# A change to a kernel

A Trainium2 kernel in raw Bass. Each change is traced through the code before it is run; then its result is given, and at the end why.

## The inputs

From the reference program:

~~~python
D_MODEL = 1024
BATCH = 1
SEQ = 256
DEPTH = 1
DEC_BATCH = 8
DEC_SEQ = 1
PAST_LEN = 2048
PAGE_SIZE = 128
N_META = 16
CONV_WIDTH = 31
D_CONV = D_MODEL
N_RET_HEADS = 4
RET_DK = D_MODEL // N_RET_HEADS
RET_DV = 2 * RET_DK
D_QK = N_RET_HEADS * RET_DK
D_V = N_RET_HEADS * RET_DV
CHUNK = 128
ROPE_BASE = 10000.0
N_GROUPS = 4
EXPERTS_PER_GROUP = 4
N_EXPERTS = N_GROUPS * EXPERTS_PER_GROUP
TOP_K_INNER = 2
D_EXPERT = D_MODEL // 2
EPS = 1e-6
D_IN = 2 * D_CONV + 2 * D_QK + 2 * D_V + 2 * D_MODEL
kernel_name = 'hybrid_conv_retention_hmoe_step'
_drawn_inputs = setup_inputs
def setup_inputs(seed: int = 0) -> dict:
    key = jax.random.key(seed)
    ks = jax.random.split(key, 32)
    def nrm(k, shape, scale):
        return jax.random.normal(k, shape, jnp.float32) * scale
    L = DEPTH
    return {
        'x_prompt': nrm(ks[0], (BATCH, SEQ, D_MODEL), 1.0),
        'x_sample': nrm(ks[1], (DEC_BATCH, DEC_SEQ, D_MODEL), 1.0),
        'state_ret': nrm(ks[2], (L, DEC_BATCH, N_RET_HEADS, RET_DK, RET_DV), 0.5),
        'state_conv': nrm(ks[3], (L, DEC_BATCH, CONV_WIDTH - 1, D_CONV), 0.5),
        'meta_tokens': nrm(ks[4], (N_META, D_MODEL), 1.0),
        'norm_mix_g': 1.0 + nrm(ks[5], (L, D_MODEL), 0.02),
        'w_in': nrm(ks[6], (L, D_MODEL, D_IN), D_MODEL ** -0.5),
        'b_gates': nrm(ks[7], (L, 2 * D_MODEL), 0.02),
        'conv_w': nrm(ks[8], (L, CONV_WIDTH, D_CONV), CONV_WIDTH ** -0.5),
        'conv_b': nrm(ks[9], (L, D_CONV), 0.02),
        'conv_ln_g': 1.0 + nrm(ks[10], (L, D_CONV), 0.02),
        'conv_ln_b': nrm(ks[11], (L, D_CONV), 0.02),
        'w_conv_out': nrm(ks[12], (L, D_CONV, D_MODEL), D_CONV ** -0.5),
        'ret_gn_g': 1.0 + nrm(ks[13], (L, D_V), 0.02),
        'w_ret_out': nrm(ks[14], (L, D_V, D_MODEL), D_V ** -0.5),
        'w_o': nrm(ks[15], (L, D_MODEL, D_MODEL), D_MODEL ** -0.5),
        'norm_ffn_g': 1.0 + nrm(ks[16], (L, D_MODEL), 0.02),
        'w_coarse': nrm(ks[17], (L, D_MODEL, N_GROUPS), D_MODEL ** -0.5),
        'b_coarse': nrm(ks[18], (L, N_GROUPS), 0.01),
        'w_fine': nrm(ks[19], (L, D_MODEL, N_EXPERTS), D_MODEL ** -0.5),
        'b_fine': nrm(ks[20], (L, N_EXPERTS), 0.01),
        'w_gate_e': nrm(ks[21], (L, N_EXPERTS, D_MODEL, D_EXPERT), D_MODEL ** -0.5),
        'w_up_e': nrm(ks[22], (L, N_EXPERTS, D_MODEL, D_EXPERT), D_MODEL ** -0.5),
        'w_down_e': nrm(ks[23], (L, N_EXPERTS, D_EXPERT, D_MODEL), D_EXPERT ** -0.5),
        'norm_final_g': 1.0 + nrm(ks[24], (D_MODEL,), 0.02),
    }
def setup_inputs(seed=0):
    import zlib
    import numpy as np
    out = dict(_drawn_inputs(seed))
    spreads = {}
    factors = {'b_gates': 8.0,
     'conv_ln_g': 19.187,
     'conv_ln_b': 18.75,
     'ret_gn_g': 21.54,
     'b_coarse': 22.365,
     'b_fine': 31.529,
     'norm_final_g': 7.822,
     'norm_ffn_g': 5.113}
    for name, (base, spread) in spreads.items():
        noise = np.random.default_rng([zlib.crc32(name.encode()), seed]).standard_normal(out[name].shape)
        drawn = base * np.exp(spread * noise) if base else spread * noise
        out[name] = __import__('jax').numpy.asarray(drawn.astype(out[name].dtype))
    for name, factor in factors.items():
        out[name] = (out[name] * factor).astype(out[name].dtype)
    return out
~~~

## The kernel

This version passes the check below. Parts that the changes do not touch are left out, as marked.

~~~python
import concourse.bass as bass
from concourse import mybir
from contextlib import ExitStack
import numpy as np
D = 1024
KT = D // 128
SEQ, NMETA, NSAMP = 256, 16, 8
TP = NMETA + SEQ
T = TP + NSAMP
TOKENS = [(0, 128), (128, 128), (256, T - 256)]
ARRIVAL = (0, 2, 1)
NH, DK, DV = 4, 256, 512
# ... lines 13 to 16 left out
NE, NG, DE = 16, 4, 512
# ... lines 18 to 20 left out
CAP = 128
N = T - NMETA
MT = [(0, 128), (128, 128), (256, N - 256)]
# ... lines 24 to 32 left out
PAR = {}
# ... lines 34 to 49 left out
def laid_out_vectors(inputs):
    A = {n: np.asarray(a) for n, a in inputs.items()}
# ... lines 52 to 63 left out
def laid_out_tokens(inputs):
    A = {n: np.asarray(inputs[n]) for n in ("meta_tokens", "x_prompt", "x_sample")}
# ... lines 66 to 82 left out
def constants():
# ... lines 84 to 87 left out
    half = DK // 2
# ... lines 89 to 97 left out
    for tt, (t0, n) in enumerate(TOKENS):
# ... lines 99 to 114 left out
NCM = NMIX // 2
# ... lines 116 to 121 left out
NCE = len(EXPERT_CHUNKS)
# ... lines 123 to 219 left out
    for tt in range(3):
# ... lines 221 to 264 left out
def build(nc, A, W, L, H2, YD, C, C2, O):
# ... lines 266 to 268 left out
    with ctx:
        def sb(name, shape, dt=f32):
            return ctx.enter_context(nc.sbuf_tensor(name, shape, dt))
        def sem(name):
            return ctx.enter_context(nc.semaphore(name))
# ... lines 274 to 288 left out
        rs2 = sb("rs2", [128, 3])
# ... lines 290 to 294 left out
        with ExitStack() as mx:
            def mo(sets):
# ... lines 297 to 304 left out
                mx.enter_context(nc.sbuf_tensor(f"hold_{s[0][0]}", [128, most // 4], f32))
# ... lines 306 to 317 left out
            u = mx.enter_context(nc.sbuf_tensor("u", [128, KT, UW], f32))
            csamp = mx.enter_context(nc.sbuf_tensor("csamp", [128, KT, NSAMP], f32))
            R6 = mo([[("qk", [128, 2, 2, T], f32)], [("gsq", [128, 4, T], f32)]])
            R7 = mo([[("rot", [128, 2, 2, T], f32)], [("S_five", [128, 2, DV], f32)]])
            S_out = mx.enter_context(nc.sbuf_tensor("S_out", [128, 2, DV], f32))
            qm = mx.enter_context(nc.sbuf_tensor("qm", [128, KT, NSAMP, NSAMP], f32))
            utok = S_out
        with ExitStack() as me:
            def mt(name, shape, dt=f32):
                return me.enter_context(nc.sbuf_tensor(name, shape, dt))
            def room(names, size):
                used = sum(-(-int(np.prod(t.shape[1:])) * 4 // 32) * 32 for t in names)
                assert used <= size, (used, size)
                if used < size:
                    mt(f"room_{names[0].name}", [128, (size - used) // 4])
            hs = KT * T * 4 * 2
            early = [mt("t_f", [128, 2, DE]), mt("sgm", [128, 2, DE]), mt("aT_hi", [128, 4, CAP], f32r),
                     mt("aT_lo", [128, 4, CAP], f32r), mt("lg", [128, 3, 20]),
                     mt("lg0", [128, 3, 20]), mt("rt", [128, 3, 64]), mt("o12", [128, 2, 3, NE]), mt("member", [128, 3, NE], f32r),
                     mt("prod", [128, 2, 3, NE]), mt("V_", [128, 2, 3, 2, NE], f32r), mt("posc", [128, 2, 3]), mt("most", [128, 2]), mt("A_", [128, 2, 3, CAP], f32r)]
            n_early = sum(-(-int(np.prod(t.shape[1:])) * 4 // 32) * 32 for t in early)
            t_f, sgm, aT_hi, aT_lo, lg, lg0, rt, o12, member, prod, V_, posc, most, A_ = early
            x_hi, x_lo = mt("x_hi", [128, 2, KT, CAP], f32r), mt("x_lo", [128, 2, KT, CAP], f32r)
            ring_hi, ring_lo = [None] * ES, [None] * ES
            ring_hi[3], ring_lo[3] = mt("ring_hi3", [128, 2048], f32r), mt("ring_lo3", [128, 2048], f32r)
            room(early + [x_hi, x_lo, ring_hi[3], ring_lo[3]], hs + ET * T * 4 * 2)
            for i in range(2):
                ring_hi[i], ring_lo[i] = mt(f"ring_hi{i}", [128, 2048], f32r), mt(f"ring_lo{i}", [128, 2048], f32r)
            Q = mt("Q", [128, 2, 3, CAP])
            room([ring_hi[0], ring_lo[0], ring_hi[1], ring_lo[1], Q], hs * 2)
            raw += [mt(f"raw{i}", [128, 2048]) for i in range(WS, RS)]
            xk = mt("xk", [128, 3, D])
# ... lines 350 to 362 stand in the diff
        for n, tt in enumerate((2, 0, 1)):
            yy[tt] = raw[raw_slot(NCM + YY_CHUNKS[n])][:, :].rearrange("p (c d) -> p c d", c=2)
        ring_hi[2], ring_lo[2] = w_hi[:, 1:3, :].rearrange("p a n -> p (a n)"), w_lo[:, 1:3, :].rearrange("p a n -> p (a n)")
        g_b, gf_b = Y[:, 0, :], xg[:, 0, :]
# ... lines 367 to 375 left out
        banks = [ctx.enter_context(nc.psum_tensor(f"bank{i}", [128, 512], f32)) for i in range(8)]
# ... lines 377 to 403 left out
        tile_ready = sem("tile_ready")
# ... lines 405 to 414 left out
        ssq_ready, std2_ready, wrg_ready, h2_ready, A_ready = (sem(n) for n in (
# ... lines 416 to 418 left out
        h2_out, mcon_in, g_in, zero_ready, count_ready = (sem(n) for n in ("h2_out", "mcon_in", "g_in", "zero_ready", "count_ready"))
# ... lines 420 to 432 left out
        def bank(name):
            return banks[TILE[name][0] % BANKS]
        def seen(e, name):
            e.wait_ge(tile_ready, TILE[name][0] + 1)
        def evacuated(e, name):
            _, f, k = TILE[name]
            if f == "F":
                e.wait_ge(fin_y, 3)
            else:
                e.wait_ge({"A": act_freed, "D": dve_freed, "K": klo_ready, "L": ylo_last}[f], k)
# ... lines 443 to 454 left out
        def chunk_done(e, k):
            s, expert, i = EXPERT_CHUNKS[k % NCE]
            if s == "d":
                seen(e, ("dn", expert, i, k // NCE))
# ... lines 459 to 486 left out
        def _(sp):
            for tt in ARRIVAL:
                t0, nt = TOKENS[tt]
                sp.dma_start(x_tok[0:nt, tt, :], L["tokens"][t0:t0 + nt]).then_inc(x_in[tt], 16)
            def load_weights(c):
                before = RAW_BEFORE[c]
                if before is None and c >= NCM:
                    sp.wait_ge(clo_ready, KT)
                elif before is not None:
                    if before < NCM:
                        sp.wait_ge(lo_ready, 2 * before + 2)
                    else:
                        sp.wait_ge(chunk_lo, before - NCM + 1)
                src = W[c if c < NCM else NCM + (c - NCM) % NCE]
                sp.dma_start(raw[raw_slot(c)][:, :], src).then_inc(raw_in[raw_slot(c)], 16)
# ... lines 502 to 508 stand in the diff
            def rows_back(rd):
                for i in range(2):
                    sp.wait_ge(y_out[i], scattered(rd + 1))
                for n, tt in enumerate((2, 0, 1)):
                    t0, nt = MT[tt]
                    sp.wait_ge(chunk_lo, NCE * rd + (YY_CHUNKS[n] + 1 if not rd else NCE))
                    sp.dma_start(yy[tt][0:nt, :, :], YD[2 * t0:2 * (t0 + nt), :].rearrange("(t c) d -> t c d", c=2)).then_inc(yy_in[tt], 16)
            rows_back(0)
            def more(r):
                sp.wait_ge(sum_done, 3 * r)
# ... lines 519 to 521 left out
            later_rounds(sp, fullest(sp), more)
            seen(sp, ("xp", NE - 1, 1, 0))
            sp.dma_start(gf_b, L["norm_final"]).then_inc(gf_in, 16)
            for n, tt in enumerate((2, 0, 1)):
                sp.wait_ge(fin_h, 2 * n + 2)
                if tt == 2:
                    sp.dma_start(O["y_sample"][:, 0, :], xk[0:8, 2, :]).then_inc(y_stored, 16)
                else:
                    sp.dma_start(O["y_prompt"][0, tt * 128:(tt + 1) * 128], xk[:, tt, :]).then_inc(y_stored, 16)
            sp.wait_ge(y_stored, 16 * 3)
            all_stored(sp)
            for i in range(2):
                sp.wait_ge(Sp_stored[i], 16 * NH)
        @block.gpsimd
        def _(pool):
# ... lines 537 to 540 left out
            def load(n):
                h, b = n // 8, n % 8
                src = A["state_ret"][0, b, h].rearrange("(t p) e -> p t e", p=128)
                pool.dma_start(state(n)[:, :, :], src).then_inc(S_in[n % SLOTS], 16)
# ... lines 545 to 578 left out
            pool.dma_start(g_b, L["norm_ffn"]).then_inc(g_in, 16)
# ... lines 580 to 592 left out
            def scatter(e, rd):
                evacuated(pool, ("dn", e, 1, rd))
                pool.indirect_dma_start(YD, bass.IndirectOffsetOnAxis(ap=idx[:, NE + e:NE + e + 1], axis=0), Y[:, e % 2, :], None,
# ... lines 596 to 616 left out
        def _(act):
# ... lines 618 to 636 left out
            def squares(half):
                for tt, (t0, nt) in enumerate(MT):
                    seen(act, ("xk", half, tt))
# ... lines 640 to 646 stand in the diff
            def scaled(n):
                act.wait_ge(S_in[n % SLOTS], 16 * (n // SLOTS + 1))
                v = state(n)[:, :, :].rearrange("p t e -> p (t e)")
                act.activation(v, v, ACT.Copy, scale=GAMMA[n // 8]).then_inc(S_scaled, 1)
# ... lines 651 to 655 left out
            for tt in ARRIVAL:
                nt = TOKENS[tt][1]
                act.wait_ge(x_in[tt], 16)
                link(act.activation(xs_tok[0:nt, tt, :], x_tok[0:nt, tt, :], ACT.Square, accum_out=ssq[0:nt, tt:tt + 1]))
                act.activation(std[0:nt, tt:tt + 1], ssq[0:nt, tt:tt + 1], ACT.Sqrt, scale=1.0 / D,
# ... lines 661 to 664 left out
            for f in range(KT):
                seen(act, ("xt", f))
                act.activation(h_hi[:, f, :], bank(("xt", f))[:, 0:T], ACT.Copy,
                               scale=par[:, PAR["norm_mix"] + f:PAR["norm_mix"] + f + 1]).then_inc(hhi_ready, 1)
# ... lines 669 to 673 left out
            for w in range(NMIX):
# ... lines 675 to 679 left out
                if w == LN_MEAN + 1:
                    all_stored(act)
                    for hf in range(2):
                        act.wait_ge(cdev_ready, hf + 1)
                        act.activation(ln_sq[:, 4 * hf:4 * hf + 4, OUT], conv[:, 4 * hf:4 * hf + 4, OUT], ACT.Square).then_inc(csq_ready, 1)
# ... lines 685 to 698 left out
                if s in ("q", "k"):
# ... lines 700 to 704 left out
                    free(act.activation(qk[:, p % 2, i % 2, cols], bank(("m", w))[:, cols], ACT.Copy,
                                        scale=1.0 if s == "q" else DK ** -0.5))
# ... lines 707 to 747 left out
                if STEP0 <= w < STEP0 + STEPS:
# ... lines 749 to 760 left out
                    if k < 16 and k % 4 == 0:
                        h = k // 4
                        for tt in range(2):
                            seen(act, ("kt", h, 0))
                            ins = act.activation(k_tok[:, tt, :], bank(("kt", h, 0))[:, tt * DK:tt * DK + DK], ACT.Copy,
                                                 scale=kdecay[:, tt, h:h + 1])
                        free(ins)
                        seen(act, ("kt", h, 1))
                        for q in (32, 0):
                            act.activation(k_two[q:q + 16, :], bank(("kt", h, 1))[0:16, 0:DK], ACT.Copy,
                                           scale=kdecay[0:16, 2, h:h + 1]).then_inc(khi_ready, 1)
# ... lines 772 to 794 left out
                    if k >= 6 and (k - 6) % 4 == 0 and k <= 18:
# ... lines 796 to 799 left out
                        act.activation(gsq[:, :, OUT], oT[:, 4 * h:4 * h + 4, OUT], ACT.Square).then_inc(osq_ready, 1)
# ... lines 801 to 806 left out
                    if k in (20, 21):
# ... lines 808 to 812 left out
                        free(act.activation(utok[0:PAD + NSAMP, q, :], bank(("ut", q))[0:PAD + NSAMP, :], ACT.Copy))
# ... lines 814 to 826 left out
                if w == LN_VAR:
                    seen(act, ("lv",))
                    free(act.activation(rstd[:, OUT], bank(("lv",))[:, OUT], ACT.Sqrt, bias=eps))
# ... lines 830 to 832 left out
                if LN_SIG <= w < LN_SIG + 4:
                    act.wait_ge(cz_ready, 1)
                    for f in range(2 * (w - LN_SIG), 2 * (w - LN_SIG) + 2):
                        g = par[:, PAR["ln_g"] + f:PAR["ln_g"] + f + 1]
                        b = par[:, PAR["ln_b"] + f:PAR["ln_b"] + f + 1]
                        act.activation(ln_sq[:, f, OUT], conv[:, f, OUT], ACT.Silu, scale=g, bias=b).then_inc(csig_ready, 1)
# ... lines 839 to 854 left out
            act.activation(rs2[:, :], rs2[:, :], ACT.Sqrt, scale=1.0 / D, bias=eps).then_inc(std2_ready, 1)
            act.activation(warm[:, 3:4], eps[0:1, :], ACT.Exp)
            act.wait_ge(ex_ready, 1)
            act.activation(rt[:, :, 0:4], rt[:, :, 0:4], ACT.Exp).then_inc(ex_ready, 1)
            act.wait_ge(d_ready, 1)
# ... lines 860 to 866 stand in the diff
                    seen(act, ("xp", e, hf, rd))
                    act.activation(x_hi[:, e % 2, 4 * hf:4 * hf + 4, :],
                                   bank(("xp", e, hf, rd))[:, :].rearrange("p (k c) -> p k c", k=4), ACT.Copy).then_inc(xhi_ready, 1)
            def experts_act(rd):
# ... lines 871 to 879 left out
                for e in range(NE + 1):
                    g = n_e + e
                    if e < NE:
                        for _ in range(2):
                            ahead()
# ... lines 885 to 891 stand in the diff
                            seen(act, ("dn", (e - 2) % NE, 1, rd if e > 1 else rd - 1))
                        act.activation(aT_hi[:, :, :], bank(("tr", e - 1, rd))[:, :].rearrange("p (k c) -> p k c", k=4),
                                       ACT.Copy).then_inc(aThi_ready, 1)
                    if e + 1 < NE:
                        x_parts(e + 1, rd)
                    if e < NE:
                        for _ in range(2):
                            ahead()
# ... lines 900 to 908 stand in the diff
                                               scale=w_s).then_inc(yhi_last, 1)
                                continue
                            if j == 0 and g >= 3:
                                act.wait_ge(y_out[(e - 1) % 2], 16 * ((g - 1) // 2 - (1 if rd else 0)))
                            seen(act, ("dn", e - 1, j, rd))
                            free(act.activation(Y[:, (e - 1) % 2, j * 512:(j + 1) * 512], y, ACT.Copy, scale=w_s))
# ... lines 915 to 921 left out
            for n, tt in enumerate((2, 0, 1)):
                nt = MT[tt][1]
                act.wait_ge(fin_y, n + 1)
                act.activation(yy[tt][0:nt, 0, :], xk[0:nt, tt, :], ACT.Square, accum_out=ssq2[0:nt, tt, 0:1]).then_inc(fin_ssq, 1)
                act.wait_ge(fin_ssq, n + 1)
                act.activation(rs2[0:nt, tt:tt + 1], ssq2[0:nt, tt, 0:1], ACT.Sqrt, scale=1.0 / D,
                               bias=eps[0:nt, :]).then_inc(fin_std, 1)
        @block.vector
        def _(dve):
# ... lines 931 to 935 left out
            def free(ins):
                ins.then_inc(dve_freed, 1)
# ... lines 938 to 944 left out
                dve.tensor_tensor(ring_view(ring_lo, k), raw[raw_slot(NCM + k)][:, :].rearrange("p (k n) -> p k n", k=4),
                                  ring_view(ring_hi, k).bitcast(f32), ALU.subtract).then_inc(chunk_lo, 1)
            def by_token(half):
# ... lines 948 to 953 stand in the diff
                    n //= 2
                    ins = dve.tensor_tensor(ln_sq[:, 0:n, OUT], src[:, 0:n, OUT], src[:, n:2 * n, OUT], ALU.add)
                    src = ln_sq
# ... lines 957 to 963 left out
            def conv_steps(k):
                for _ in range(k):
# ... lines 966 to 973 left out
                    out, src = conv[:, f, NMETA:TP], u[:, f, NMETA + t:t + TP]
                    if t == 0:
                        evacuated(dve, ("m", UNIT[("glu_a", f)]))
                        dve.tensor_scalar(out, src, w_t, par[:, PAR["conv_b"] + f:PAR["conv_b"] + f + 1],
                                          ALU.mult, ALU.add).then_inc(conv_step, 1)
                    else:
                        dve.wait_ge(conv_step, c - 1)
                        dve.scalar_tensor_tensor(out=out, in0=src, scalar=w_t, in1=out, op0=ALU.mult,
# ... lines 982 to 986 left out
            for n_tt, tt in enumerate(ARRIVAL):
# ... lines 988 to 990 left out
                dve.tensor_scalar(xs_tok[0:nt, tt, :], x_tok[0:nt, tt, :], std[0:nt, tt:tt + 1], None, ALU.mult).then_inc(xs_ready, 1)
            lo(0)
            dve.wait_ge(vec_in, 16)
            for f in range(KT):
                dve.wait_ge(hhi_ready, f + 1)
                free(dve.scalar_tensor_tensor(out=h_lo[:, f, :], in0=bank(("xt", f))[:, 0:T],
                                              scalar=par[:, PAR["norm_mix"] + f:PAR["norm_mix"] + f + 1],
                                              in1=h_hi[:, f, :].bitcast(f32), op0=ALU.mult, op1=ALU.subtract))
            lo(1)
            dve.tensor_tensor(wrg[:, :, :], wr, par[:, PAR["norm_ffn"]:PAR["norm_ffn"] + KT].rearrange("p (k a) -> p k a", a=1)
                              .broadcast_to([128, KT, 20]), ALU.mult).then_inc(wrg_ready, 1)
            cos2 = cst("cos").rearrange("p (a t) -> p a t", a=1).broadcast_to([128, 2, T])
            sin2 = cst("sin").rearrange("p (a t) -> p a t", a=1).broadcast_to([128, 2, T])
            for w in range(NMIX):
# ... lines 1005 to 1016 left out
                if s in ("q", "k") and i % 2 == 1:
                    p = (0 if s == "q" else 4) + i // 2
                    dst, cols = (qT, OUT) if s == "q" else (kT, slice(0, T))
# ... lines 1020 to 1024 left out
                    dve.tensor_tensor(rot[:, 0, :, cols], qk[:, p % 2, :, cols], cos2[:, :, cols], ALU.mult)
                    link(dve.tensor_tensor(rot[:, 1, :, cols], qk[:, p % 2, :, cols], sin2[:, :, cols], ALU.mult))
                    dve.tensor_tensor(dst[:, i - 1, cols], rot[:, 0, 0, cols], rot[:, 1, 1, cols], ALU.subtract)
                    dve.tensor_tensor(dst[:, i, cols], rot[:, 1, 0, cols], rot[:, 0, 1, cols], ALU.add).then_inc(rot_ready, 1)
                if s == "glu_a":
                    evacuated(dve, ("m", w - 2))
                    seen(dve, ("m", w))
                    free(dve.tensor_tensor(u[:, i, PAD:UW], bank(("m", w))[:, 0:T], sg[:, i % 2, :], ALU.mult))
                    n["u"] = 2 * (i // 2) - 1 if i % 2 == 0 else i
                if s == "gret":
                    evacuated(dve, ("m", w))
                    g = par[:, PAR["gn_g"] + i:PAR["gn_g"] + i + 1]
                    dve.scalar_tensor_tensor(out=oT[:, i, OUT], in0=oT[:, i, OUT], scalar=g, in1=sg[:, i % 2, OUT],
                                             op0=ALU.mult, op1=ALU.mult).then_inc(y_ready, 1)
                if s == "gate_b":
                    evacuated(dve, ("m", FIRST["ret"] + 2 * i + 1))
                    dve.wait_ge(sig_ready, i + 1)
                    free(dve.tensor_tensor(yb[:, i, OUT], yb[:, i, OUT], sg[:, i % 2, OUT], ALU.mult))
                if s == "cout":
                    seen(dve, ("m", w))
                    dve.wait_ge(ga_ready, 1)
                    free(dve.tensor_tensor(ga[:, i, OUT], bank(("m", w))[:, OUT], ga[:, i, OUT], ALU.mult))
                    evacuated(dve, ("m", w))
                    dve.tensor_tensor(yb[:, i, OUT], yb[:, i, OUT], ga[:, i, OUT], ALU.add).then_inc(m_ready, 1)
                if s == "wo":
# ... lines 1050 to 1052 left out
                    free(dve.tensor_tensor(xT[:, i, :], bank(("m", w))[:, 0:N], xT[:, i, :], ALU.add))
                    if i == 4:
# ... lines 1055 to 1061 left out
                        dve.tensor_copy(lg0[:, 0:2, :], b[:, 0:40].rearrange("p (t n) -> p t n", t=2))
                        free(dve.tensor_copy(lg0[0:8, 2, :], b[0:8, 40:60]))
                        evacuated(dve, ("lg", 0))
# ... lines 1065 to 1070 stand in the diff
                        dve.wait_ge(sc_in, 16)
                    wb = cw[:, f:f + 1, 0:CW - 1].broadcast_to([128, NSAMP, CW - 1])
                    v = stT[:, f, :].rearrange("p (b t) -> p b t", b=NSAMP)
                    link(dve.tensor_tensor(v, v, wb, ALU.mult))
# ... lines 1075 to 1087 left out
                if STEP0 <= w < STEP0 + STEPS:
# ... lines 1089 to 1094 left out
                    if k < 16 and k % 4 == 0:
# ... lines 1096 to 1098 left out
                        dve.tensor_tensor(P[:, NMETA:272], b[:, NMETA:272], mask[:, h, NMETA:272], ALU.mult)
                        dve.tensor_tensor(P[:, 272:416], b[:, 272:416], mask[:, h, 0:144], ALU.mult)
                        free(dve.tensor_tensor(P[0:16, 416:432], b[0:16, 416:432], mask[0:16, h, 0:16], ALU.mult))
                    if k < 16:
                        h = k // 4
                        for j in range(2):
# ... lines 1105 to 1107 left out
                            for dt in range(2):
                                st = state(2 * k + j)[:, dt, :]
                                f = 2 * h + dt
                                ins = dve.scalar_tensor_tensor(out=st, in0=bank(("vb", k, j))[:, :],
                                                               scalar=kT[:, f, TP + smp:TP + smp + 1], in1=st,
                                                               op0=ALU.mult, op1=ALU.add)
                            free(ins)
                    if k < 16 and k % 4 == 0:
                        h = k // 4
                        dve.wait_ge(khi_ready, 2 * h + 2)
                        dve.scalar_tensor_tensor(out=k_two[64:80, :], in0=bank(("kt", h, 1))[0:16, 0:DK], scalar=kdecay[0:16, 2, h:h + 1],
                                                 in1=k_two[0:16, :].bitcast(f32), op0=ALU.mult, op1=ALU.subtract).then_inc(klo_ready, 1)
                        dve.wait_ge(phi_ready, 2 * h + 2)
                        dve.tensor_tensor(P_two[64:80, :], P[0:16, 416:432], P_two[0:16, :].bitcast(f32), ALU.subtract).then_inc(plo_ready, 1)
                    if k >= 6 and (k - 6) % 4 == 0 and k <= 18:
# ... lines 1123 to 1125 left out
                        mb = bank(("gm", h))[:, OUT].rearrange("p (a t) -> p a t", a=1).broadcast_to([128, 4, N])
                        v = oT[:, 4 * h:4 * h + 4, OUT]
                        free(dve.tensor_tensor(v, v, mb, ALU.subtract))
                    if k >= 7 and (k - 7) % 4 == 0 and k <= 19:
# ... lines 1130 to 1132 left out
                        rb = rstd[:, OUT].rearrange("p (a t) -> p a t", a=1).broadcast_to([128, 4, N])
                        v = oT[:, 4 * h:4 * h + 4, OUT]
                        dve.wait_ge(osq_ready, h + 1)
                        dve.tensor_tensor(v, v, rb, ALU.mult).then_inc(std_ready, 1)
                        dve.wait_ge(std_ready, h + 1)
                conv_steps(conv_quota(w))
                if 0 < w - STEP0 <= KT:
                    f = w - STEP0 - 1
                    dve.scalar_tensor_tensor(out=conv[:, f, TP:T], in0=u[:, f, PAD + TP:UW], scalar=cw[:, f, CW - 1:CW],
                                             in1=csamp[:, f, :], op0=ALU.mult, op1=ALU.add).then_inc(csamp_done, 1)
# ... lines 1143 to 1148 left out
                if w == LN_MEAN:
                    seen(dve, ("lm",))
                    mb = bank(("lm",))[:, OUT].rearrange("p (a t) -> p a t", a=1).broadcast_to([128, 4, N])
# ... lines 1152 to 1154 left out
                    free(dve.nop())
# ... lines 1156 to 1158 left out
                if w == LN_VAR:
                    evacuated(dve, ("lv",))
                    link(dve.reciprocal(rstd[:, OUT], rstd[:, OUT]))
                    rb = rstd[:, OUT].rearrange("p (a t) -> p a t", a=1).broadcast_to([128, KT, N])
                    dve.tensor_tensor(conv[:, :, OUT], conv[:, :, OUT], rb, ALU.mult).then_inc(cz_ready, 1)
                    dve.wait_ge(cz_ready, 1)
                if LN_OUT < w <= LN_OUT + 4:
# ... lines 1166 to 1171 stand in the diff
            b = bank(("lg", 1))
            dve.tensor_tensor(lg[:, 0:2, :], b[:, 0:40].rearrange("p (t n) -> p t n", t=2), lg0[:, 0:2, :], ALU.add)
            free(dve.tensor_tensor(lg[0:8, 2, :], b[0:8, 40:60], lg0[0:8, 2, :], ALU.add))
            dve.wait_ge(std2_ready, 2)
            link(dve.reciprocal(rs2[:, :], rs2[:, :]))
            link(dve.tensor_tensor(lg[:, :, :], lg[:, :, :], rs2[:, :].rearrange("p (t a) -> p t a", a=1).broadcast_to([128, 3, 20]), ALU.mult))
            link(dve.tensor_tensor(lg[:, :, :], lg[:, :, :], br.rearrange("p (a n) -> p a n", a=1).broadcast_to([128, 3, 20]), ALU.add))
            dve.wait_ge(mcon_in, 16)
            rank4, rank16 = (mcon[:, MCON[f"rank{n}"]:MCON[f"rank{n}"] + n].rearrange("p (a k) -> p a k", a=1).broadcast_to([128, 3, n])
# ... lines 1181 to 1184 left out
            o1, o2 = o12[:, 0, :, :], o12[:, 1, :, :]
            def first_max(out, src, high, rank, n):
                link(dve.tensor_tensor(tmp[:, :, 0:n], src, high.broadcast_to([128, 3, n]), ALU.is_equal))
                link(dve.tensor_tensor(tmp[:, :, 0:n], tmp[:, :, 0:n], rank, ALU.mult))
                link(dve.tensor_reduce(out=top, in_=tmp[:, :, 0:n], axis=AX.X, op=ALU.max))
                link(dve.tensor_tensor(out, tmp[:, :, 0:n], top.broadcast_to([128, 3, n]), ALU.is_equal))
            link(dve.tensor_reduce(out=v1, in_=L4, axis=AX.X, op=ALU.max))
            dve.tensor_tensor(ex, L4, v1.broadcast_to([128, 3, 4]), ALU.subtract).then_inc(ex_ready, 1)
            first_max(og, L4, v1, rank4, 4)
            link(dve.tensor_scalar(og, og, -1.0, 3.0e38, ALU.add, ALU.mult))
            link(dve.tensor_tensor(sel.rearrange("p t (g i) -> p t g i", g=4), F16.rearrange("p t (g i) -> p t g i", g=4),
                                   og.rearrange("p t (g a) -> p t g a", a=1).broadcast_to([128, 3, 4, 4]), ALU.add))
            link(dve.tensor_reduce(out=v1, in_=sel, axis=AX.X, op=ALU.max))
            first_max(o1, sel, v1, rank16, 16)
            link(dve.scalar_tensor_tensor(out=sel, in0=o1, scalar=-3.0e38, in1=sel, op0=ALU.mult, op1=ALU.add))
            link(dve.tensor_reduce(out=v2, in_=sel, axis=AX.X, op=ALU.max))
# ... lines 1201 to 1220 stand in the diff
            for c in range(2):
                dve.tensor_tensor(prod[:, c, 0:2, :], psrc[:, 0:2, :], o12[:, c, 0:2, :], ALU.mult)
                ins = dve.tensor_tensor(prod[0:8, c, 2, :], psrc[0:8, 2, :], o12[0:8, c, 2, :], ALU.mult)
# ... lines 1224 to 1226 left out
            def places(rd):
# ... lines 1228 to 1231 left out
                dve.tensor_tensor(A_[:, :, :, :].rearrange("p c t s -> p (c t) s"), iota.rearrange("p (a s) -> p a s", a=1).broadcast_to([128, 6, CAP]),
                                  posc[:, :, :].rearrange("p c (t a) -> p (c t) a", a=1).broadcast_to([128, 6, CAP]), ALU.is_equal).then_inc(A_ready, 1)
                if rd == 0:
                    for tt, (_, nt) in enumerate(MT):
                        dve.scalar_tensor_tensor(out=pl[0:nt, :, tt], in0=psrc[0:nt, tt, LAST[0]:NE], scalar=1.0,
                                                 in1=member.bitcast(f32)[0:nt, tt, LAST[0]:NE], op0=ALU.add, op1=ALU.mult)
                    free(dve.tensor_reduce(out=most[:, 0:1], in_=b[:, 3 * NE:4 * NE], axis=AX.X, op=ALU.max))
                seen(dve, ("idx", rd))
                ins = dve.tensor_scalar(idx[:, :], bank(("idx", rd))[:, 0:2 * NE], float(ABSENT), None, ALU.add)
                ins.then_inc(idx_ready, 1)
                dve.wait_ge(idx_ready, rd + 1)
# ... lines 1243 to 1249 stand in the diff
            dve.wait_ge(ex_ready, 2)
            link(dve.tensor_reduce(out=pg, in_=ex, axis=AX.X, op=ALU.add))
# ... lines 1252 to 1254 left out
            link(dve.reciprocal(v1, v1))
            w1, w2 = (wts[:, c, :].rearrange("p (t a) -> p t a", a=1) for c in range(2))
# ... lines 1257 to 1263 stand in the diff
                              pl[:, :, :].rearrange("p e (t a) -> p (e t) a", a=1).broadcast_to([128, 6, CAP]), ALU.is_equal).then_inc(q_ready, 1)
            slot_weights(0)
            for i in range(2):
                seen(dve, ("pt", i))
                free(dve.tensor_copy(pt[:, i, :], bank(("pt", i))[:, 0:N]))
            def x_parts(e, rd):
                for hf in range(2):
                    dve.wait_ge(xhi_ready, 2 * (rd * NE + e) + hf + 1)
                    sl = slice(4 * hf, 4 * hf + 4)
                    free(dve.tensor_tensor(x_lo[:, e % 2, sl, :], bank(("xp", e, hf, rd))[:, :].rearrange("p (k c) -> p k c", k=4),
                                           x_hi[:, e % 2, sl, :].bitcast(f32), ALU.subtract))
            def experts_dve(rd):
# ... lines 1276 to 1289 left out
                for e in range(NE + 1):
# ... lines 1291 to 1297 left out
                    if e > 0:
                        dve.wait_ge(aThi_ready, g)
                        free(dve.tensor_tensor(aT_lo[:, :, :], bank(("tr", e - 1, rd))[:, :].rearrange("p (k c) -> p k c", k=4),
# ... lines 1301 to 1303 left out
                    if e < NE:
                        for _ in range(2):
                            ahead()
                        seen(dve, ("hu", e, rd))
# ... lines 1308 to 1314 stand in the diff
            def y_low(e, j):
                evacuated(dve, ("ws", 0))
# ... lines 1317 to 1323 stand in the diff
            def row_sum(rd, tt, part):
                nt = MT[tt][1]
                if part == 0:
                    dve.wait_ge(yy_in[tt], 16 * (rd + 1))
                    link(dve.tensor_tensor(yy[tt][0:nt, 0, :], yy[tt][0:nt, 0, :], yy[tt][0:nt, 1, :], ALU.add))
                else:
                    dve.tensor_tensor(xk[0:nt, tt, :], xk[0:nt, tt, :], yy[tt][0:nt, 0, :], ALU.add).then_inc(sum_done, 1)
            def last_added(n, tt, j):
                nt = MT[tt][1]
                b = o_samp if (tt, j) == (1, 1) else bank(("fin", tt, j))
                dve.wait_ge(fin_ready, n)
                sl = slice(512 * j, 512 * j + 512)
                ins = dve.tensor_tensor(xk[0:nt, tt, sl], xk[0:nt, tt, sl], b[0:nt, :], ALU.add)
# ... lines 1337 to 1345 left out
            def scaled(n, tt):
                nt = MT[tt][1]
                dve.wait_ge(fin_std, n + 1)
                dve.reciprocal(rs2[0:nt, tt:tt + 1], rs2[0:nt, tt:tt + 1]).then_inc(fin_h, 1)
                dve.wait_ge(fin_h, 2 * n + 1)
                dve.scalar_tensor_tensor(out=xk[0:nt, tt, :], in0=xk[0:nt, tt, :], scalar=rs2[0:nt, tt:tt + 1], in1=gf_b[0:nt, :],
                                         op0=ALU.mult, op1=ALU.mult).then_inc(fin_h, 1)
# ... lines 1353 to 1363 left out
            for k, (tt, j) in enumerate(FINAL):
# ... lines 1365 to 1367 left out
            for k, tt in enumerate((2, 0, 1)):
                scaled(k, tt)
        @block.tensor
        def _(pe):
# ... lines 1372 to 1590 left out
            for tt, (_, nt) in enumerate(MT):
                for k in range(tt + 1):
                    nk = MT[k][1]
                    lhs = before if k == tt else ones
                    pe.matmul(b[0:nt, tt * NE:(tt + 1) * NE], lhs[0:nk, 0:nt], member[0:nk, k, :], start=k == 0, stop=k == tt)
            for k, (_, nk) in enumerate(MT):
# ... lines 1597 to 1599 left out
            def find(rd):
                pe.wait_ge(A_ready, rd + 1)
                b = opened(("idx", rd))
                for c in range(2):
                    for tt, (_, nt) in enumerate(MT):
                        ins = pe.matmul(b[:, 0:2 * NE], A_[0:nt, c, tt, :], V_[0:nt, c, tt, :, :].rearrange("p v e -> p (v e)"),
                                        start=c == 0 and tt == 0, stop=c == 1 and tt == 2)
                done(ins)
            def weigh(rd):
                pe.wait_ge(vw_ready, 1)
# ... lines 1610 to 1616 stand in the diff
                pe.wait_ge(q_ready, 1)
                for i in range(2):
                    b = opened(("pt", i))
                    for tt, (t0, nt) in enumerate(MT):
                        ins = pe.transpose(b[:, t0:t0 + nt], Q[0:nt, i, tt, :], ident[0:nt, 0:nt])
                    done(ins)
            def last_part(i, tt, j):
                t0, nt = MT[tt]
                b = o_samp if (tt, j) == (1, 1) else bank(("fin", tt, j))
                for n_y, y in enumerate((x_hi, x_lo)):
# ... lines 1627 to 1637 left out
            def stream(out, chunk, rd, xh, xl, first, last):
# ... lines 1639 to 1641 left out
                for kk in range(4):
                    for j, (a, b) in enumerate(((xh, hi), (xl, hi), (xh, lo))):
# ... lines 1644 to 1646 left out
            def experts_pe(rd):
# ... lines 1648 to 1657 left out
                for e in range(NE + 1):
                    if e < NE:
                        evacuated(pe, ("xp", e, 1, rd))
                        b = opened(("hg", e, rd))
                        for i in range(2):
                            ins = stream(b[:, :], ("g", e, i), rd, x_hi[:, e % 2, 4 * i:4 * i + 4], x_lo[:, e % 2, 4 * i:4 * i + 4],
# ... lines 1664 to 1711 left out
def kernel(**inputs):
# ... lines 1713 to 1720 left out
    W = nc.dram_tensor("weights", w.shape, _mybir.dt.from_np(w.dtype), kind="ExternalInput").ap()
    for name in _INS:
        a = _np.ascontiguousarray(inputs[name])
        arrays[f"in_{name}"] = a
        A[name] = nc.dram_tensor(f"in_{name}", a.shape, _mybir.dt.from_np(a.dtype), kind="ExternalInput").ap()
# ... lines 1726 to 1747 left out
~~~

## The check

Each version is built for the chip and then run in the instruction-level simulator with its race detector on. The run must end, and the outputs must be finite and agree with the reference within bounds. A version can fail by a data race, a semaphore race, a deadlock, NaN or inf, wrong values, a read of memory that it has not written, or a refusal by the build. The simulator fills memory that was never written with NaN and refuses most reads of bytes that still belong to an earlier tile.

## Change 1, to the kernel above

~~~diff
--- before.py
+++ after.py
@@ -350,13 +350,12 @@
             mcon = mt("mcon", [128, NMCON])
             Y = mt("Y", [128, 2, D])
             xg = mt("xg", [128, 2, D])
-            VW = mt("VW", [128, 2, 3, NE])
+            VW = mt("VW", [128, 2, 3, 2, NE])
             pt = mt("pt", [128, 2, N], f32r)
-            wslot = mt("wslot", [128, NE])
+            wslot = mt("wslot", [128, 2, NE])
             pl = mt("pl", [128, 2, 3])
             count_r = mt("count_r", [128, 256], f32r)
         with ExitStack() as me:
-            me.enter_context(nc.sbuf_tensor("over_early", [128, n_early // 4], f32))
             h2 = me.enter_context(nc.sbuf_tensor("h2", [128, 3, D], f32))
         YY_CHUNKS = (NCE - 5, NCE - 4, NCE - 3)
         yy = [None] * 3
@@ -502,7 +501,7 @@
             for c in range(NCM + RS + 2):
                 load_weights(c)
             for tt, (t0, nt) in enumerate(MT):
-                sp.wait_ge(h2_ready, 2 * tt + 2)
+                sp.wait_ge(h2_ready, 4 + tt)
                 sp.dma_start(H2[t0:t0 + nt, :], h2[0:nt, tt, :]).then_inc(h2_out, 16)
             for c in range(NCM + RS + 2, NCM + NCE):
                 load_weights(c)
@@ -640,7 +639,9 @@
                     n_sq = 3 * half + tt
                     if n_sq >= 2:
                         act.wait_ge(ssq_ready, n_sq - 1)
-                    act.activation(sgm[0:nt, n_sq % 2, :], bank(("xk", half, tt))[0:nt, :], ACT.Square,
+                    if n_sq == 0:
+                        act.wait_ge(g_in, 16)
+                    act.activation(Y[0:nt, 1, 512 * (n_sq % 2):512 * (n_sq % 2) + 512], bank(("xk", half, tt))[0:nt, :], ACT.Square,
                                    accum_out=ssq2[0:nt, tt, half:half + 1]).then_inc(ssq_ready, 1)
             def free(ins):
                 ins.then_inc(act_freed, 1)
@@ -860,7 +861,7 @@
             act.activation(rt[:, :, 8:9], rt[:, :, 8:9], ACT.Exp).then_inc(d_ready, 1)
             act.activation(warm[:, 4:5], eps[0:1, :], ACT.Silu)
             for tt, (t0, nt) in enumerate(MT):
-                act.wait_ge(h2_ready, 2 * tt + 2)
+                act.wait_ge(h2_ready, 4 + tt)
                 free(act.activation(xk[0:nt, tt, 512:1024], bank(("xk", 1, tt))[0:nt, :], ACT.Copy))
             def x_parts(e, rd):
                 for hf in range(2):
@@ -885,7 +886,9 @@
                         if g >= 2:
                             evacuated(act, ("hu", (e - 2) % NE, rd if e >= 2 else rd - 1))
                         seen(act, ("hg", e, rd))
-                        free(act.activation(sgm[:, e % 2, :], bank(("hg", e, rd))[:, :], ACT.Silu))
+                        if e == 0:
+                            evacuated(act, ("ws", rd))
+                        free(act.activation(sgm[:, e % 2, :], bank(("hg", e, rd))[:, :], ACT.Silu, scale=wslot[:, 1, e:e + 1]))
                     if e > 0:
                         seen(act, ("tr", e - 1, rd))
                         if g > 1:
@@ -900,9 +903,7 @@
                     if e > 0:
                         for j in range(2):
                             ahead()
-                            y, w_s = bank(("dn", e - 1, j, rd))[:, :], wslot[:, e - 1:e]
-                            if e == 1 and j == 0:
-                                evacuated(act, ("ws", rd))
+                            y, w_s = bank(("dn", e - 1, j, rd))[:, :], wslot[:, 0, e - 1:e]
                             if rd == 0 and e - 1 in LAST:
                                 seen(act, ("dn", e - 1, j, rd))
                                 act.activation(x_hi[:, (e - 1) % 2, 4 * j:4 * j + 4, :].rearrange("p k c -> p (k c)"), y, ACT.Copy,
@@ -948,6 +949,12 @@
                 for tt, (t0, nt) in enumerate(MT):
                     dve.wait_ge(ssq_ready, 3 * half + tt + 1)
                     free(dve.tensor_copy(xk[0:nt, tt, half * 512:(half + 1) * 512], bank(("xk", half, tt))[0:nt, :]))
+            def gained(half, tt):
+                nt, sl = MT[tt][1], slice(512 * half, 512 * half + 512)
+                src = bank(("xk", 1, tt))[0:nt, :] if half else xk[0:nt, tt, sl]
+                if half:
+                    seen(dve, ("xk", 1, tt))
+                dve.tensor_tensor(h2[0:nt, tt, sl], src, g_b[0:nt, sl], ALU.mult).then_inc(h2_ready, 1)
             def halved(src):
                 n = KT
                 while n > 1:
@@ -1065,6 +1072,11 @@
                         lo_chunk(0)
                     if i == 5:
                         lo_chunk(1)
+                    if i == 6:
+                        dve.wait_ge(g_in, 16)
+                        evacuated(dve, ("xk", 0, 2))
+                        for tt in range(3):
+                            gained(0, tt)
                 if 6 <= w < 6 + KT:
                     f = w - 6
                     if w == 6:
@@ -1166,6 +1178,8 @@
                     for f in range(2 * (w - LN_OUT - 1), 2 * (w - LN_OUT)):
                         dve.wait_ge(chi_ready, f + 1)
                         dve.tensor_tensor(c_lo[:, f, OUT], ln_sq[:, f, OUT], c_hi[:, f, OUT].bitcast(f32), ALU.subtract).then_inc(clo_ready, 1)
+            for tt in range(2):
+                gained(1, tt)
             dve.wait_ge(ssq_ready, 6)
             dve.tensor_tensor(rs2[:, :], ssq2[:, :, 0], ssq2[:, :, 1], ALU.add).then_inc(std2_ready, 1)
             seen(dve, ("lg", 1))
@@ -1201,20 +1215,15 @@
             first_max(o2, sel, v2, rank16, 16)
             dve.tensor_tensor(member[:, :, :], o1, o2, ALU.add).then_inc(member_ready, 1)
             dve.tensor_tensor(dd, v2, v1, ALU.subtract).then_inc(d_ready, 1)
-            dve.wait_ge(g_in, 16)
-            def normed(tt):
-                nt = MT[tt][1]
-                for half, src in enumerate((xk[0:nt, tt, 0:512], bank(("xk", 1, tt))[0:nt, :])):
-                    sl = slice(512 * half, 512 * half + 512)
-                    dve.scalar_tensor_tensor(out=h2[0:nt, tt, sl], in0=src, scalar=rs2[0:nt, tt:tt + 1], in1=g_b[0:nt, sl],
-                                             op0=ALU.mult, op1=ALU.mult).then_inc(h2_ready, 1)
             rows = mcon[:, MCON["rows"]:MCON["rows"] + 12].rearrange("p (c v t) -> p c v t", c=2, v=2)
             for c in range(2):
                 for v in range(2):
                     dve.tensor_tensor(V_[:, c, :, v, :], o12[:, c, :, :],
                                       rows[:, c, v, :].rearrange("p (t a) -> p t a", a=1).broadcast_to([128, 3, NE]), ALU.mult)
-            for tt in range(3):
-                normed(tt)
+            gained(1, 2)
+            for c in range(2):
+                dve.tensor_tensor(VW[:, c, :, 1, :], o12[:, c, :, :],
+                                  rs2[:, :].rearrange("p (t a) -> p t a", a=1).broadcast_to([128, 3, NE]), ALU.mult)
             seen(dve, ("pos",))
             b = bank(("pos",))
             psrc = b[:, 0:3 * NE].rearrange("p (t e) -> p t e", t=3)
@@ -1243,7 +1252,7 @@
                 free(dve.memset(most[:, 1:2], 0.0))
             def slot_weights(rd):
                 seen(dve, ("ws", rd))
-                free(dve.tensor_copy(wslot[:, :], bank(("ws", rd))[:, 0:NE]))
+                free(dve.tensor_copy(wslot[:, :, :].rearrange("p v e -> p (v e)"), bank(("ws", rd))[:, 0:2 * NE]))
             places(0)
             evacuated(dve, ("pos",))
             dve.tensor_copy(most_i[:, :], most[:, 0:1]).then_inc(pos_ready, 1)
@@ -1257,7 +1266,7 @@
             link(dve.tensor_tensor(w1, v1, pg, ALU.mult))
             link(dve.tensor_tensor(w2, w1, dd, ALU.mult))
             for c, w_c in enumerate((w1, w2)):
-                ins = dve.tensor_tensor(VW[:, c, :, :], o12[:, c, :, :], w_c.broadcast_to([128, 3, NE]), ALU.mult)
+                ins = dve.tensor_tensor(VW[:, c, :, 0, :], o12[:, c, :, :], w_c.broadcast_to([128, 3, NE]), ALU.mult)
             ins.then_inc(vw_ready, 1)
             link(dve.tensor_scalar(pl[:, :, :], pl[:, :, :], -1.0, None, ALU.add))
             dve.tensor_tensor(Q[:, :, :, :].rearrange("p e t s -> p (e t) s"), iota.rearrange("p (a s) -> p a s", a=1).broadcast_to([128, 6, CAP]),
@@ -1308,7 +1317,10 @@
                         if g >= 2:
                             seen(dve, ("tr", (e - 2) % NE, rd if e >= 2 else rd - 1))
                         evacuated(dve, ("hg", e, rd))
-                        free(dve.tensor_tensor(t_f[:, e % 2, :], bank(("hu", e, rd))[:, :], sgm[:, e % 2, :], ALU.mult))
+                        if e == 0:
+                            evacuated(dve, ("ws", rd))
+                        free(dve.scalar_tensor_tensor(out=t_f[:, e % 2, :], in0=bank(("hu", e, rd))[:, :], scalar=wslot[:, 1, e:e + 1],
+                                                      in1=sgm[:, e % 2, :], op0=ALU.mult, op1=ALU.mult))
                     if e > 0:
                         for _ in range(2):
                             ahead()
@@ -1317,7 +1329,7 @@
                 dve.wait_ge(yhi_last, 2 * (e - LAST[0]) + j + 1)
                 sl = slice(4 * j, 4 * j + 4)
                 b = bank(("dn", e, j, 0))
-                ins = dve.scalar_tensor_tensor(out=x_lo[:, e % 2, sl, :].rearrange("p k c -> p (k c)"), in0=b[:, :], scalar=wslot[:, e:e + 1],
+                ins = dve.scalar_tensor_tensor(out=x_lo[:, e % 2, sl, :].rearrange("p k c -> p (k c)"), in0=b[:, :], scalar=wslot[:, 0, e:e + 1],
                                                in1=x_hi[:, e % 2, sl, :].rearrange("p k c -> p (k c)").bitcast(f32),
                                                op0=ALU.mult, op1=ALU.subtract)
                 ins.then_inc(ylo_last, 1)
@@ -1610,7 +1622,7 @@
                 b = opened(("ws", rd))
                 for c in range(2):
                     for tt, (_, nt) in enumerate(MT):
-                        ins = pe.matmul(b[:, 0:NE], A_[0:nt, c, tt, :].bitcast(f32), VW[0:nt, c, tt, :],
+                        ins = pe.matmul(b[:, 0:2 * NE], A_[0:nt, c, tt, :].bitcast(f32), VW[0:nt, c, tt, :, :].rearrange("p v e -> p (v e)"),
                                         start=c == 0 and tt == 0, stop=c == 1 and tt == 2)
                 done(ins)
             def last_places():
~~~

### Trace

**Step 1. The hunks, in order.**
- Allocation: `VW` becomes [128,2,3,2,NE] and `wslot` becomes [128,2,NE]. The filler `over_early` goes, so `h2` starts at the overlay's base.
- SP: the H2 store waits `h2_ready` 4+tt instead of 2·tt+2.
- ACT `squares`: the scratch output moves from `sgm` to halves of `Y[:,1,:]`, with a `g_in` wait at n_sq 0.
- ACT copy of `("xk",1,tt)`: waits 4+tt.
- ACT gate: `Silu` gains `scale=wslot[:,1,e:e+1]`, and the `ws` wait moves to e==0. Y scales use `wslot[:,0,...]`.
- DVE: new `gained(half, tt)`, called for half 0 at wo i==6, for (1,0) and (1,1) before the `ssq_ready` 6 wait, and for (1,2) in place of `normed`. `normed` is removed.
- DVE: `VW[...,1,:]` = o12·rs2, `VW[...,0,:]` = o12·weight. `wslot` copies 32 columns.
- DVE: `t_f` becomes a three-operand product with `wslot[:,1]`. `y_low` uses `wslot[:,0]`.
- PE: the `ws` matmul has 32 columns.

**Step 2. Where h2 lands.** `h2` is 3·1024·4 = 12288 bytes. In `early`, `t_f` is 4096, `sgm` 4096, `aT_hi` 2048 and `aT_lo` 2048: 12288 exactly. So `h2` covers those four and stops before `lg`, `lg0`, `rt` and `o12`. Does `squares` still scribble over `h2`? No, its output is now in `Y[:,1]`. The first `sgm` write by the expert loop follows `seen(act, ("hg", e, rd))`, which depends on gathered rows. The gather's wait on `h2_out` is in left-out lines; the old `h2` under x_hi needed the same chain.

**Step 3. What lived under h2 before.** The region's size includes `hs`, the pair of KT·T tensors. The first DVE write is at wo i==6, after `bank(("m", w))` was consumed for that w, so every earlier PE matmul has completed, since matmuls complete in program order. Before the change `sgm` and `lg0`, in the same span, were written around wo. The overlay sets there are left out, so the exact owner cannot be named. No conflict is visible.

**Step 4. Counts on h2_ready.** Increments run (0,0)=1, (0,1)=2, (0,2)=3, (1,0)=4, (1,1)=5, (1,2)=6. Tile 0 is complete at 4, tile 1 at 5, tile 2 at 6. The SP and ACT waits at 4+tt match. Only DVE increments it, in order.

**Step 5. gained(0, tt).** It reads `xk` half 0, written by DVE in `by_token(0)`, and waits `evacuated(dve, ("xk", 0, 2))`, a count from DVE's own `free`. Where `by_token(0)` is called is left out; it must precede i==6 on DVE. `g_b` is covered by `dve.wait_ge(g_in, 16)`. The pool's wait before loading `g_b` is left out, so an earlier need for `g_in` cannot be fully traced. `Y[:,1]` sits beside `g_b`; the ACT wait on `g_in` orders its first write after whatever the pool waited for.

**Step 6. The arithmetic.** The old `h2` was xk·rs2·g; now it is xk·g. Slot column 1 is A_ᵀ(o12·rs2), which selects the token's rs2 into its slot. Then Silu(rs2·hg) and hu·rs2·sgm restore the normalisation. An empty slot gives 0, and Silu(0)·0 = 0. `rs2` is final after `link(dve.reciprocal(rs2[:, :], rs2[:, :]))`, ahead of the `VW[...,1,:]` products. `vw_ready` rises on a later DVE instruction, so both halves are done when PE reads. Correct.

**Step 7. Operand legality.** The `t_f` op has one PSUM tensor (`hu`), SBUF `sgm` and a [128,1] scalar, all starting at partition 0. The Trainium skill's PSUM page limits VectorE to one PSUM tensor input, which holds. ACT scale as a [128,1] pointer is legal. The 32-column output lies in one bank. VW is read as [nt, 32], contiguous.

**Step 8. Waits on ws.** Round 0: `slot_weights(0)` runs on DVE before `x_parts` and `experts_dve`, so the e==0 waits on ACT and DVE are satisfiable. PE needs x_lo from DVE for hg, which comes after `slot_weights(0)`, so no cycle appears. For later rounds the position of `slot_weights(rd)` is in left-out lines. The last reads of `wslot` in a round are still the Y scales, so the overwrite hazard is no worse.

**Step 9. gained(1, tt) against squares(1).** `gained(1, tt)` reads `bank(("xk", 1, tt))[0:nt, :]` after only `seen(dve, ("xk", 1, tt))`. ACT in `squares(1)` does `seen(act, ("xk", half, tt))`, waits `ssq_ready` n_sq−1, then reads `bank(("xk", half, tt))[0:nt, :]` with Square. For tt=0, n_sq is 3 and ACT needs `ssq_ready` 2, from its own squares of half 0. Both engines are released by the same PE completion.

Does any line order the two reads? Formerly DVE touched this bank only after `dve.wait_ge(ssq_ready, 6)`, so all Squares were finished. Now `for tt in range(2): gained(1, tt)` stands in front of that wait. `by_token(0)` orders itself only with half 0, through ssq_ready 1 to 3. The ACT copy waits on `h2_ready`, but that comes after the Squares. So for tt 0 and 1, ACT and DVE may read the same bank in all four quadrants together. `gained(1,2)` is after the ssq wait and is ordered.

**Step 10. Does a read against a read count?** The Trainium skill's PSUM page states that ScalarE-read with VectorE-read on one bank and quadrant raises `PSUM_COLLISION` and mostly returns wrong data, reads included. These are two accesses to one PSUM bank that nothing orders. A detector looking only for a write among the pair would miss it; the printed lines do not say which rule applies.

**Step 11. Release of the banks.** The `xk,1` banks are freed by the ACT copy after `h2_ready` 4+tt, so PE cannot reopen one under `gained`. That part closes.

**Step 12. Weighing.** The values, counts, sizes and slots hold in what is printed. The fault met first is the unordered ACT Square and DVE multiply on `("xk",1,0)`, then on `("xk",1,1)`, released by the same PE increment. Less likely are a hang through an early `g_in` or `ws` wait in unseen lines. The forecast is a PSUM bank conflict, with real doubt over whether two reads are reported.

Verdict before the run: it fails with a data race (chance of passing: 42 in 100).

### Result

The version failed with a data race.

~~~text
PsumBankConflict: PSUM bank conflict (core 0): Activation READ(bank6) and the earlier DVE READ(bank6) both use PSUM bank 6, partitions 0-31, and nothing orders them: the earlier instruction is DVE instruction #669 and engine Activation is only synchronized with DVE instructions through #668.
Prior Instruction I-5320 : DVE TensorTensor wait:S[tile_ready]>=217 out=[dt.float32@h2_set+512:[[3072, 128], [1, 512]]] in=[dt.float32@bank6_set:[[512, 128], [1, 512]], dt.float32@Y_set+512:[[2048, 128], [1, 512]]] op=AluOpType.mult  update:S[h2_ready]++1
Current Instruction I-2349 : ACT Activation wait:S[ssq_ready]>=2 out=[dt.float32@Y_set+1536:[[2048, 128], [1, 512]], dt.float32@ssq2_set+1:[[6, 128], [1, 1]]] in=[dt.float32@bank6_set:[[512, 128], [1, 512]], 0, 1, 0] func=ActivationFunctionType.Square  update:S[ssq_ready]++1
~~~

## Trying a fix

Step 9 found this. DVE #669 is `gained(1, 0)`: it waits `tile_ready` 217 and reads bank6. Activation's Square of the same bank waits only `ssq_ready` 2. A repair can let each half-1 product wait for its own Square, number 4 + tt; `gained(1, 1)` has the same slip.

~~~diff
--- before.py
+++ after.py
@@ -955,4 +955,5 @@
                 if half:
                     seen(dve, ("xk", 1, tt))
+                    dve.wait_ge(ssq_ready, 4 + tt)
                 dve.tensor_tensor(h2[0:nt, tt, sl], src, g_b[0:nt, sl], ALU.mult).then_inc(h2_ready, 1)
             def halved(src):
~~~

Square (1, tt) raises `ssq_ready` to 4 + tt, so the bank read by DVE follows the one by Activation. DVE waited for 6 right behind these two calls before, with nothing else between, so the earlier waits should add no cycle. No count or space changes. What stays open is a fault hidden behind this one, above all the earlier `ws` waits in later rounds, whose placement is left out. A pass is likely. Chance of passing: 82 in 100.

The patched version passed the check.

The run confirms that each half-1 product now follows its own Square, for tiles 0 and 1; the patched version was not run on a chip. This cures the fault. It gives up the overlap of each product with the same bank's Square, and makes the `seen` above it redundant. The cause's "waits only `ssq_ready` 2" is too narrow: `seen(act, ("xk", half, tt))` stands before it.

## Why change 1 failed

The deciding rule is that two engines must not read one PSUM bank and quadrant unordered, even where neither writes. It comes from the message and from the Trainium skill's PSUM page. Before the change, `normed` read these banks behind `dve.wait_ge(ssq_ready, 6)`. That page measured ScalarE and VectorE reads raising `PSUM_COLLISION` with wrong data on trn2, so overlap would harm a chip. This kernel on a chip: not run.

The trace in hindsight. The forecast of a bank conflict was right, and step 9 decided it. Step 10's doubt whether two reads count is settled: they do.

Step 3 is false where it puts "`sgm` and `lg0`, in the same span" as `h2`. That span is the first 12288 bytes (4096 + 4096 + 2048 + 2048), and `lg0` lies after it, behind `lg`, as step 2 says.

Step 3 rested on the left-out overlay sets, step 5 on the unseen call of `by_token(0)` and the pool's unseen wait before it loads `g_b`, and step 8 on the unseen place of `slot_weights` in later rounds. The patched version keeps these parts and passed, so the check found no fault there, and the hang through `g_in` or `ws` that step 12 ranked lower did not occur.

To carry over. When a change moves one engine's PSUM read ahead of a wait on another engine's work, check whether the other engine also accesses the same bank and quadrant: a shared wait on the producing matmul does not order the two reads, and read against read conflicts too.
